# A change to a kernel

A Trainium2 kernel in raw Bass. Each change is traced through the code before it is run; then its result is given, and at the end why.

## The inputs

From the reference program:

~~~python
D_MODEL = 1024
BATCH = 1
SEQ = 128
DEPTH = 4
DEC_BATCH = 1
DEC_SEQ = 128
PAST_LEN = 128
GRID_W = 64
N_MIXERS = 4
N_LAYERS_FOURIER = (DEPTH + 3) // 4
N_LAYERS_NA = (DEPTH + 2) // 4
N_LAYERS_GMLP = (DEPTH + 1) // 4
N_LAYERS_SSD = DEPTH // 4
N_MOD = 6
EPS = 1e-6
NEG_INF = -1e30
FNET_GROUPS = 8
FNET_GROUP_DIM = D_MODEL // FNET_GROUPS
NA_HEADS = 16
NA_HEAD_DIM = D_MODEL // NA_HEADS
NA_WIN_ROWS_MAX = 8
NA_WIN_COLS = 16
NA_COL_BLOCK = 16
NA_COL_BAND = NA_COL_BLOCK + NA_WIN_COLS
CTX_Q_BLOCK = 128
GMLP_CHUNK = 128
GMLP_DFF = 2 * D_MODEL
GMLP_GROUPS = 8
GMLP_GROUP_DIM = GMLP_DFF // GMLP_GROUPS
SSD_D_INNER = 2 * D_MODEL
SSD_HEAD_DIM = 64
SSD_HEADS = SSD_D_INNER // SSD_HEAD_DIM
SSD_GROUPS = 8
SSD_STATE = 128
SSD_CONV = 4
SSD_CHUNK = 128
SSD_CONV_DIM = SSD_D_INNER + 2 * SSD_GROUPS * SSD_STATE
SSD_PROJ = SSD_D_INNER + SSD_CONV_DIM + 2 * SSD_HEADS
MOE_GROUPS = 4
MOE_EXPERTS_PER_GROUP = 4
MOE_EXPERTS = MOE_GROUPS * MOE_EXPERTS_PER_GROUP
~~~

The reference program's inputs, by name, type and shape:

~~~text
x_prompt: float32 [1, 128, 1024]
x_sample: float32 [1, 128, 1024]
cache_k: float32 [1, 1, 16, 128, 64]
cache_v: float32 [1, 1, 16, 128, 64]
state_ssm_fwd: float32 [1, 1, 32, 64, 128]
state_ssm_bwd: float32 [1, 1, 32, 64, 128]
c: float32 [1, 1024]
c_ctx: float32 [1024]
ada_w: float32 [4, 1024, 6144]
ada_b: float32 [4, 6144]
norm1_g: float32 [4, 1024]
norm2_g: float32 [4, 1024]
final_g: float32 [1024]
fnet_w_o: float32 [1, 1024, 1024]
na_w_qkv: float32 [1, 1024, 3072]
na_w_o: float32 [1, 1024, 1024]
na_rpb: float32 [1, 16, 15, 31]
gmlp_w_in: float32 [1, 1024, 4096]
gmlp_g_v: float32 [1, 2048]
gmlp_w_s: float32 [1, 8, 128, 128]
gmlp_b_s: float32 [1, 8, 128]
gmlp_w_out: float32 [1, 2048, 1024]
ssd_w_in: float32 [1, 1024, 6208]
ssd_conv_w: float32 [1, 4, 4096]
ssd_conv_b: float32 [1, 4096]
ssd_a_log: float32 [1, 2, 32]
ssd_dt_bias: float32 [1, 2, 32]
ssd_d_skip: float32 [1, 32]
ssd_g_norm: float32 [1, 2048]
ssd_w_out: float32 [1, 2048, 1024]
moe_w_gr: float32 [4, 1024, 4]
moe_b_gr: float32 [4, 4]
moe_w_er: float32 [4, 1024, 16]
moe_b_er: float32 [4, 16]
moe_w_gate: float32 [4, 16, 1024, 512]
moe_w_up: float32 [4, 16, 1024, 512]
moe_w_down: float32 [4, 16, 512, 1024]
~~~

## The kernel

This version passes the check below. Parts that the changes do not touch are left out, as marked.

~~~python
import numpy as np
import concourse.bass as bass
from concourse import mybir
from contextlib import ExitStack
FP32 = mybir.dt.float32
ALU = mybir.AluOpType
ACT = mybir.ActivationFunctionType
AX = mybir.AxisListType
P = 128
D = 1024
DC = D // P
S = 2
T = S * P
# ... lines 14 to 16 left out
SLOT_COLS = 512
NMOD = 6
HEADS = 16
HD = 64
# ... lines 21 to 25 left out
SG = 8
HPG = 4
# ... lines 28 to 45 left out
    head, after = late_ada(n)
# ... lines 47 to 62 left out
LOADS = [(n, w) for n in range(DEPTH) for w in MIX[n] + MOE]
AT = {nw: k for k, nw in enumerate(LOADS)}
# ... lines 65 to 78 left out
    room, before, use = [None] * len(LOADS), [None] * len(LOADS), [0] * len(LOADS)
    last, uses, entered = {}, [0] * (RING + 3), set()
# ... lines 81 to 99 left out
        last[b] = k
# ... lines 101 to 114 left out
def build(nc, a, o):
    ctx = ExitStack()
    with ctx:
# ... lines 118 to 122 left out
        hid = sb("hid", [P, S, D])
        xn = sb("xn", [P, S, D])
        at = sb("at", [P, DC, T])
        gate = sb("gate", [P, 2, S, D])
# ... lines 127 to 140 left out
        stat = sb("stat", [P, 32])
        outtmp = sb("outtmp", [P, 2, SLOT_COLS])
# ... lines 143 to 152 left out
        arena = sb("arena", [P, ARENA])
# ... lines 154 to 178 left out
        vtok = carve(4096, S, D)
# ... lines 180 to 182 left out
        oT = at
        prob = carve(12288, 3, 512)
        probT = carve(13824, 2, 512)
# ... lines 186 to 213 left out
        psum = ctx.enter_context(nc.psum_tensor("psum", [P, 8, 512], FP32))
        ps = [psum[:, i, :] for i in range(8)]
        def bank(i, *shape):
            v = ps[i][:, :int(np.prod(shape))]
            if len(shape) == 2:
                v = v.rearrange("p (a b) -> p a b", a=shape[0])
            elif len(shape) == 3:
                v = v.rearrange("p (a b c) -> p a b c", a=shape[0], b=shape[1])
            return v
# ... lines 223 to 227 left out
        def slot(k):
            return rooms[ROOM[k]].rearrange("p (c n) -> p c n", c=DC)
        spill_w = [gate[:, 0, :, :].rearrange("p s n -> p (s n)"), acc[:, :, :].rearrange("p s n -> p (s n)")]
# ... lines 231 to 236 left out
        slot_done = sem("slot_done")
# ... lines 238 to 247 left out
        gate_saved, gate_in = sem("gate_saved"), sem("gate_in")
        sq_done, var_ready, rstd_ready, xn_ready = sem("sq_done"), sem("var_ready"), sem("rstd_ready"), sem("xn_ready")
        tr_mm, at_act, at_dve = sem("tr_mm"), sem("at_act"), sem("at_dve")
        o_mm, h_ready = sem("o_mm"), sem("h_ready")
# ... lines 252 to 266 left out
        qk_mm, qk_ev, v_mm, v_ev = sem("qk_mm"), sem("qk_ev"), sem("v_mm"), sem("v_ev")
        kt_mm, kt_ev = sem("ktok_mm"), sem("ktok_ev")
        s_mm, nm_ready, e_ready, p_ready = sem("scores_mm"), sem("nmax_ready"), sem("exp_ready"), sem("prob_ready")
        t_mm, pt_ready, av_mm, ot_ready = sem("probT_mm"), sem("probT_ready"), sem("av_mm"), sem("oT_ready")
# ... lines 271 to 281 left out
        seg_ready, dec_ready, m_ready = sem("seg_ready"), sem("decay_ready"), sem("mix_ready")
        cbw_ready = sem("cbw_ready")
        dtx_ready, yg_mm, y_done = sem("dtx_ready"), sem("yg_mm"), sem("y_done")
        off_ev = sem("off_ev")
        st_out = [sem("states_out_even"), sem("states_out_odd")]
        h0_in = [sem("h0_in_even"), sem("h0_in_odd")]
# ... lines 288 to 294 stand in the diff
            return w[rows0:rows0 + D, cols].rearrange("(c p) n -> p c n", p=P)
        ctx.enter_context(nc.allow_non_contiguous_dma("small constants, weight blocks by rows"))
        block = ctx.enter_context(nc.Block())
        @block.sync
        def _(sp):
            def room_free(k):
                n = LOADS[k][0]
                if BEFORE[k] is not None:
                    sp.wait_ge(slot_done, BEFORE[k] + 1)
                if ROOM[k] >= RING and ISSUE[FIRST_IN[ROOM[k], n]] == k:
                    if ROOM[k] == RING + 2:
                        sp.wait_ge(h_ready, 8 * n + 4)
                    elif n == 1:
                        sp.wait_ge(ot_ready, S * DC)
# ... lines 309 to 313 left out
            def load(k, dst, src):
                room_free(k)
                sp.dma_start(dst, src).then_inc(full[ROOM[k]], 16)
            def dense_of(n, w):
                kind, j = w[0], int(w[1:]) if w != "DT" else 0
                if kind == "O":
                    if n == 0:
                        return block_of(a["fnet_w_o"][0], 0, slice(j * SLOT_COLS, (j + 1) * SLOT_COLS))
                    if n == 1:
                        return block_of(a["na_w_o"][0], 0, slice(j * SLOT_COLS, (j + 1) * SLOT_COLS))
                    w_out = a["gmlp_w_out"] if n == 2 else a["ssd_w_out"]
                    return block_of(w_out[0], j % 2 * D, slice(j // 2 * SLOT_COLS, (j // 2 + 1) * SLOT_COLS))
                src, j = {"Q": (a["na_w_qkv"], j), "I": (a["gmlp_w_in"], j), "X": (a["ssd_w_in"], 4 + j), "Z": (a["ssd_w_in"], j)}[kind]
                return block_of(src[0], 0, slice(j * SLOT_COLS, (j + 1) * SLOT_COLS))
            sp.dma_start(vecs[:, :], a["vecs"]).then_inc(vecs_in, 16)
            for k in ISSUE:
# ... lines 330 to 333 left out
                if k == AT[0, "O0"]:
# ... lines 335 to 338 left out
                if k == 2:
                    sp.dma_start(hid[:, 0, :], a["x_prompt"][0]).then_inc(x_in, 16)
                    sp.dma_start(hid[:, 1, :], a["x_sample"][0]).then_inc(x_in, 16)
                if "." not in w:
                    if w == "DT":
                        load(k, slot(k)[:, :, 0:64], block_of(a["ssd_w_in"][0], 0, slice(2 * D + XBC, 2 * D + XBC + 64)))
                    else:
                        load(k, slot(k), dense_of(n, w))
# ... lines 347 to 350 left out
                else:
                    x, e = (int(v) for v in w[1:].split("."))
                    c = 2 if w[0] == "D" else 4
                    rows = a[{"G": "moe_w_gate", "U": "moe_w_up", "D": "moe_w_down"}[w[0]]][l].rearrange("e (p c) n -> p e c n", p=P)
# ... lines 355 to 360 left out
                if w == f"D{LAST}.1":
                    sp.wait_ge(ov_known, n + 1)
                    flag = sp.value_load(ovi[0:1, 0:1], min_val=0, max_val=1)
                    with sp.If(flag > 0):
                        sp.wait_ge(v_go, 1 * n + 1)
                        with sp.Fori(0, E) as e:
                            for q, wn in enumerate(("moe_w_gate", "moe_w_up", "moe_w_down")):
# ... lines 368 to 372 left out
                                for h in range(2):
                                    c = 4 if q < 2 else 2
                                    dst = spill_w[h].rearrange("p (c n) -> p c n", c=c)
                                    src = rows[:, :, c * h:c * h + c, :].rearrange("o p c n -> p (o c) n")
                                    sp.dma_start(dst, src).then_inc(v_w, 16)
# ... lines 378 to 380 left out
        def _(pool):
            pool.memset(condp[:, :, :], 0.0).then_inc(condp_zero, 1)
            def gate_spread(n, which):
# ... lines 384 to 388 left out
                pool.dma_start(gate[:, which, :, :], gate_rows[n, which].partition_broadcast(P)).then_inc(gate_in, 16)
            for j in range(EG):
                pool.memset(first[:, j:j + 1], float(EG - j)).then_inc(pool_chain, 1)
            for n, l in enumerate(LAYERS):
# ... lines 393 to 395 left out
                if l in small_in:
                    if n:
                        pool.wait_ge(h_ready, 8 * n)
                if l == 1:
# ... lines 400 to 405 left out
                    pool.wait_ge(v_ev, S * 2)
                    pool.dma_start(o["new_cache_v"][0, 0].rearrange("h t d -> t h d"),
                                   vtok[:, 0, :].rearrange("p (h d) -> p h d", h=HEADS)).then_inc(kv_out, 16)
# ... lines 409 to 416 left out
                if l == 3:
# ... lines 418 to 431 left out
                    pool.dma_start(acs_rows, outtmp[:, 0, 0:P]).then_inc(acs_saved, 16)
# ... lines 433 to 472 left out
            pool.wait_ge(slot_done, AT[DEPTH - 1, f"U{LAST - 1}.1"] + 1)
# ... lines 474 to 484 left out
        def _(pe):
            def arrive(k):
                pe.wait_ge(full[ROOM[k]], (32 if ROOM[k] == RING + 2 else 16) * (USE[k] + 1))
# ... lines 488 to 492 left out
            def dense_tok(k, s, dst, src=at, c0=0, nk=DC, start=True, stop=True, cols=SLOT_COLS, wc0=0):
                for c in range(nk):
                    last = nc.tensor.matmul(dst, src[:, c0 + c, s * P:(s + 1) * P], slot(k)[:, wc0 + c, 0:cols],
                                            start=(start and c == 0), stop=(stop and c == nk - 1))
                return last
# ... lines 498 to 506 left out
            def first_map():
                for j in range(2):
                    k = AT[0, f"O{j}"]
                    arrive(k)
                    for s in range(S):
                        last = dense_tok(k, s, ps[out_bank(0, j, s)][:, :], ft)
                        if s == 0:
                            last.then_inc(o_mm, 1)
                    last.then_inc(slot_done, 1)
                    for q in (2 * j, 2 * j + 1):
                        ada_slot(0, f"A0.2.{q}")
            def map_part(n, s, j, kk, src, halves):
                k = AT[n, f"O{j * halves + kk}"]
                arrive(k)
                if n == 2 and s == 0:
                    pe.wait_ge(sp_ev, SG // 2 * (kk + 1))
                last = dense_tok(k, s, ps[out_bank(n, j, s)][:, :], src, kk * DC, DC, kk == 0, kk == halves - 1)
                if s:
                    last.then_inc(slot_done, 1)
                elif kk == halves - 1:
                    last.then_inc(o_mm, 1)
            def scan_map(n, s, j, q):
# ... lines 529 to 531 left out
                if s == 0 and q == 3:
                    last.then_inc(o_mm, 1)
                if s and q % 2:
                    last.then_inc(slot_done, 1)
            def ada_slot(n, w):
# ... lines 537 to 546 left out
                last.then_inc(slot_done, 1)
                if q == QUARTERS - 1:
                    for m in range(4):
                        for g in range(4):
                            hh, i = divmod(l * NMOD * DC + r * 16 + g * 4 + m, 96)
# ... lines 552 to 584 left out
            def stream_logits(n, s):
                pe.wait_ge(at_act, S * (2 * n + 1) + s + 1)
                pe.wait_ge(at_dve, S * (2 * n + 1) + s + 1)
                for r in range(2):
                    for g in range(4):
                        last = nc.tensor.matmul(ps[4][LOGITS * g:LOGITS * (g + 1), s * P:(s + 1) * P], wr[:, LAYERS[n], 4 * r + g, :],
                                                at[:, 4 * r + g, s * P:(s + 1) * P], start=(r == 0), stop=(r == 1))
# ... lines 592 to 595 left out
            def stream_tokens(n, s):
                for h in range(2):
                    for c in range(4):
                        last = nc.tensor.transpose(bank(2 * s + h, 4, P)[:, c, :], at[:, 4 * h + c, s * P:(s + 1) * P], mat("ident"))
# ... lines 600 to 602 left out
            for hh in range(2):
                at0 = VEC_AT["ada_b"][0] + 96 * hh
                last = nc.tensor.transpose(bank(5, 2, P)[0:96, hh, :], vecs[:, at0:at0 + 96], mat("ident"))
# ... lines 606 to 608 left out
            for n, l in enumerate(LAYERS):
# ... lines 610 to 618 left out
                if l == 0:
                    def fourier_rows(u):
                        s, gp = divmod(u, 4)
                        if u >= 2:
                            pe.wait_ge(f1_ev, u - 1)
                        for gi in range(2):
                            last = nc.tensor.matmul(bank(u % 2, 2, 256)[:, gi, :], at[:, 2 * gp + gi, s * P:(s + 1) * P],
# ... lines 626 to 628 left out
                    def fourier_cols(u):
# ... lines 630 to 632 left out
                        for gi in range(2):
                            dst = bank(2 + u % 2, 2, P)[:, gi, :]
                            src = f1[:, u % 2, :].rearrange("p (g x c) -> p g x c", g=2, x=2)
                            nc.tensor.matmul(dst, src[:, gi, 0, :], mat("seq_c"), start=True, stop=False)
                            last = nc.tensor.matmul(dst, src[:, gi, 1, :], mat("seq_ns"), start=False, stop=True)
# ... lines 638 to 640 left out
                            fourier_rows(u)
                        if u >= 1:
                            fourier_cols(u - 1)
                        if u % 2 and u < 8:
                            ada_slot(0, f"A0.1.{u // 2}")
                    ada_turned(0, 1)
# ... lines 647 to 653 stand in the diff
                            for mh in range(2):
                                u = 2 * j + mh
                                if u >= 4:
                                    pe.wait_ge(qk_ev, u - 3)
                                for m in range(2):
                                    last = dense_chan(k, 2 * mh + m, bank(u % 4, 2, T)[:, m, :])
# ... lines 660 to 668 stand in the diff
                    for h in range(2):
                        for c in range(4):
                            last = nc.tensor.transpose(bank(4 + h, 4, P)[:, c, :], kT[:, 4 * h + c, 0:P], mat("ident"))
# ... lines 672 to 678 stand in the diff
                            pe.wait_ge(e_ready, u - 1)
                        dst = psum[:, 2 * (u % 2):2 * (u % 2) + 2, :]
                        for hh in range(2):
                            r = slice(HD * hh, HD * (hh + 1))
                            last = nc.tensor.matmul(dst[:, hh, 0:P], qT[r, j, s * P:(s + 1) * P], kT[r, j, s * P:(s + 1) * P],
                                                    start=True, stop=True)
                            if s:
                                last = nc.tensor.matmul(dst[:, hh, P:2 * P], qT[r, j, P:2 * P], kcT[r, j, :], start=True, stop=True)
                        last.then_inc(s_mm, 1)
# ... lines 688 to 708 stand in the diff
                        last.then_inc(av_mm, 1)
                    U = S * DC
# ... lines 711 to 723 stand in the diff
                elif l == 2:
                    for i, j in enumerate(V_FIRST):
                        k = AT[n, f"I{j}"]
                        arrive(k)
                        for x in range(2):
# ... lines 729 to 734 left out
                            else:
                                last = dense_tok(k, x, ps[u % 4][:, :])
                            last.then_inc(slot_done if x else m_mm, 1)
# ... lines 738 to 751 left out
                    for kk in range(2):
                        for j in range(2):
                            map_part(n, 0, j, kk, uT, 2)
                    for j in range(2):
                        if j:
                            stream_turned(n, 1, 0)
                        for kk in range(2):
                            map_part(n, 1, j, kk, uT, 2)
                else:
                    k = AT[n, "DT"]
                    arrive(k)
                    for s in range(S):
                        last = dense_tok(k, s, ps[4][:, s * 64:(s + 1) * 64], cols=64)
                    last.then_inc(slot_done, 1)
                    for j in range(8):
                        k = AT[n, f"X{j}"]
                        arrive(k)
                        for x in range(2):
# ... lines 770 to 774 left out
                            last.then_inc(slot_done if x else x_mm, 1)
# ... lines 776 to 790 left out
                    def z_half(j, s, half, dst):
                        last = dense_tok(k_z + j, s, dst, c0=half * DC // 2, wc0=half * DC // 2, nk=DC // 2,
                                         start=(half == 0), stop=(half == 1))
                        if half:
                            last.then_inc(slot_done if s else z_mm, 1)
# ... lines 796 to 916 left out
                def pair_rows(x, w, b):
# ... lines 918 to 927 left out
                    last.then_inc(slot_done, 2)
# ... lines 929 to 944 left out
                def down_product(x):
# ... lines 946 to 959 left out
                    last.then_inc(slot_done, 2)
# ... lines 961 to 1034 left out
        def _(act):
# ... lines 1036 to 1040 left out
            A(biasT[0:96, :, :], bank(5, 2, P)[0:96, :, :], ACT.Copy).then_inc(bias_ev, 1)
            def ada_evicted(l, r):
# ... lines 1043 to 1045 left out
                if r == 0:
                    A(adarow[:, :], ps[7][:, :], ACT.Copy).then_inc(ada_ev, 1)
                elif r == 1:
# ... lines 1049 to 1051 left out
                    A(adarow[64:P, :], ps[7][64:P, :], ACT.Copy).then_inc(ada_ev, 1)
                else:
# ... lines 1054 to 1056 left out
                    A(gaterow[64:P, :], ps[7][64:P, :], ACT.Copy).then_inc(ada_ev, 1)
# ... lines 1058 to 1063 left out
            def stream_stats(n, which, s):
                t = 2 * n + which
                if t:
                    act.wait_ge(h_ready, 8 * n + ((2 if n else 3, 4)[s] if which else (-2, 0)[s]))
                if s or t:
                    act.wait_ge(sq_done, S * t + s)
                A(squares[which if n else 1][:, 0, :], hid[:, s, :], ACT.Square, accum_out=stat[:, s:s + 1]).then_inc(sq_done, 1)
                act.wait_ge(var_ready, S * t + s + 1)
                A(stat[:, 4 + s:5 + s], stat[:, 2 + s:3 + s], ACT.Sqrt).then_inc(rstd_ready, 1)
# ... lines 1073 to 1075 left out
            def stream_scaled(n, which, s):
# ... lines 1077 to 1079 left out
                for c in range(4):
                    last = A(at[:, c, s * P:(s + 1) * P], bank(2 * s, 4, P)[:, c, :], ACT.Identity,
# ... lines 1082 to 1086 left out
            def stream_tokens(n, s):
                for h in range(2):
                    act.wait_ge(tok_mm, 4 * n + 2 * s + h + 1)
                    A(xn[:, s, :].rearrange("p (c q) -> p q c", c=DC)[:, h * 64:(h + 1) * 64, :],
                      ps[2 * s + h].rearrange("p (q c) -> p q c", c=DC), ACT.Copy).then_inc(tok_ev, 1)
            for n, l in enumerate(LAYERS):
# ... lines 1093 to 1096 left out
                if l == 0:
                    for u in range(8):
# ... lines 1099 to 1101 left out
                        A(f1[:, u % 2, :], ps[u % 2][:, :], ACT.Copy).then_inc(f1_ev, 1)
                    ada_evicted(0, 1)
                elif l == 1:
                    for u in range(8):
                        j, mh = divmod(u, 2)
                        if mh:
                            act.wait_ge(slot_done, AT[n, f"Q{j}"] + 1)
                        else:
                            act.wait_ge(qk_mm, j + 1)
                        if u < 4:
                            A(qT[:, 2 * u:2 * u + 2, :], bank(u % 4, 2, T), ACT.Copy, scale=HD ** -0.5).then_inc(qk_ev, 1)
                        else:
                            A(kT[:, 2 * u - 8:2 * u - 6, :], bank(u % 4, 2, T), ACT.Copy).then_inc(qk_ev, 1)
                        if mh:
                            late_evicted(n, j)
                    U = S * DC
                    for i in range(U + 2):
                        if i < U:
# ... lines 1120 to 1123 left out
                            for hh in range(2):
                                last = A(prob[:, i % 3, hh * w:(hh + 1) * w], ps[2 * (i % 2) + hh][:, 0:w], ACT.Exp,
                                         bias=nmax[:, i, hh:hh + 1], accum_out=esum[:, i, hh:hh + 1])
                            last.then_inc(e_ready, 1)
                        if i >= 2:
                            v = i - 2
                            act.wait_ge(t_mm, v + 1)
# ... lines 1131 to 1137 stand in the diff
                        j = V_FIRST[i]
                        if x:
                            act.wait_ge(slot_done, AT[n, f"I{j}"] + 1)
                        else:
                            act.wait_ge(m_mm, i + 1)
                        if j < 4:
# ... lines 1144 to 1148 left out
                        if u == 7:
                            act.wait_ge(m_ev, 8)
                            for s in range(S):
                                A(acc[:, :, :].rearrange("p a b -> p (a b)"), vg[:, s, :], ACT.Square,
                                  accum_out=stat[:, 6 + s:7 + s]).then_inc(vsq, 1)
                                act.wait_ge(vsq, s + 1)
                            for s in range(S):
                                act.wait_ge(vvar, s + 1)
                                A(stat[:, 10 + s:11 + s], stat[:, 8 + s:9 + s], ACT.Sqrt).then_inc(vrstd, 1)
                else:
# ... lines 1159 to 1165 left out
                    for u in range(17):
                        if u < 16:
                            j, x = divmod(u, 2)
                            if x:
                                act.wait_ge(slot_done, AT[n, f"X{j}"] + 1)
# ... lines 1171 to 1179 left out
                        if u == 5:
                            act.wait_ge(cum_mm, 1)
                            A(outtmp[:, 0, 0:P], ps[4][:, 0:P], ACT.Copy).then_inc(acs_ready, 1)
                            A(acs[:, :, :], ps[5][:, 128:256].rearrange("p (s h) -> p s h", s=S), ACT.Copy)
# ... lines 1184 to 1187 left out
                    def gate_z(j, s, src):
                        if s:
                            act.wait_ge(slot_done, AT[n, f"Z{j}"] + 1)
# ... lines 1191 to 1196 left out
                    def y_square(s):
# ... lines 1198 to 1200 left out
                        A(at[:, :, :].rearrange("p a b -> p (a b)"), zs[:, s, :], ACT.Square,
                          accum_out=stat[:, 12 + s:13 + s]).then_inc(ysq, 1)
                    def y_root(s):
                        act.wait_ge(yvar, s + 1)
                        A(stat[:, 16 + s:17 + s], stat[:, 14 + s:15 + s], ACT.Sqrt).then_inc(yrstd, 1)
# ... lines 1206 to 1212 left out
                    def operands_copied(u):
# ... lines 1214 to 1217 left out
                        A(xtok[:, u % 4, :], ps[0][:, :], ACT.Copy).then_inc(xt_ev, 1)
                    operands_copied(0)
                    for i in range(S * SG + 1):
                        if i + 1 < S * SG:
                            operands_copied(i + 1)
                        if i < S * SG:
                            act.wait_ge(seg_ready, i + 1)
                            for h in range(HPG):
                                seg = segs[:, i % 2, h * P:(h + 1) * P]
                                hh = i % SG * HPG + h
                                last = A(seg, seg, ACT.Exp, bias=adt[:, i // SG, SH + hh:SH + hh + 1])
                            last.then_inc(dec_ready, 1)
                        if 1 <= i <= SG:
# ... lines 1231 to 1233 left out
                            A(stout[:, (i - 1) % 2, :], ps[4][:, :], ACT.Copy).then_inc(off_ev, 1)
# ... lines 1235 to 1261 left out
                def gathered(x):
                    G = PAIRS * n + x
                    for t in range(2):
                        act.wait_ge(xg_mm, 2 * G + t + 1)
                        A(xg[:, x % 2, 4 * t:4 * t + 4, :], bank(4 + t, 4, P), ACT.Copy).then_inc(xg_ev, 1)
                    act.wait_ge(gt_mm, G + 1)
                    A(ghT[:, x % 3, :], ps[3][:, 0:T], ACT.Copy).then_inc(gt_ev, 1)
                def y_evicted(x):
                    act.wait_ge(slot_done, AT[n, f"D{x}.1"] + 1)
                    A(ysb[:, x % 2, :].rearrange("p (j n) -> p j n", j=2), psum[:, 6:8, :], ACT.Copy).then_inc(y_ev, 1)
                def spilled():
                    with act.Fori(0, E) as e:
                        for s in range(S):
# ... lines 1275 to 1278 left out
                            A(vactT[:, :, :], bank(2, 4, P), ACT.Copy).then_inc(v_t_ev, 1)
# ... lines 1280 to 1282 left out
                for x in range(PAIRS):
                    act.wait_ge(slot_done, AT[n, f"G{x}.1"] + 1)
# ... lines 1285 to 1291 left out
                    A(actT[:, :, :], bank(2, 4, P), ACT.Copy).then_inc(actT_ev, 1)
# ... lines 1293 to 1305 left out
        def _(dve):
            V = nc.vector
            count = [0]
            def link(ins):
                count[0] += 1
                ins.then_inc(dve_chain, 1)
                dve.wait_ge(dve_chain, count[0])
# ... lines 1313 to 1316 left out
            def root_input(col_in, col_out, width, signal):
                link(V.tensor_scalar(stat[:, col_out:col_out + 1], stat[:, col_in:col_in + 1], 1.0 / width, EPS, ALU.mult, ALU.add))
                V.reciprocal(stat[:, col_out:col_out + 1], stat[:, col_out:col_out + 1]).then_inc(signal, 1)
# ... lines 1320 to 1322 left out
            def norm_scale(t, s):
                dve.wait_ge(rstd_ready, S * t + s + 1)
                if t == 2 * len(LAYERS):
                    link(V.tensor_scalar(xn[:, s, :], hid[:, s, :], stat[:, 4 + s:5 + s], None, ALU.mult))
                    dve.wait_ge(finalg_in, 16)
                    V.tensor_tensor(xn[:, s, :], xn[:, s, :], finalg[:, 0, :], ALU.mult).then_inc(fin_ready, 1)
                else:
                    V.tensor_scalar(xn[:, s, :], hid[:, s, :], stat[:, 4 + s:5 + s], None, ALU.mult).then_inc(xn_ready, 1)
            def stream_modulated(n, which, s):
# ... lines 1332 to 1334 left out
                for c in range(4, DC):
                    last = V.tensor_scalar(at[:, c, s * P:(s + 1) * P], bank(2 * s + 1, 4, P)[:, c - 4, :],
                                           gscs[n % 2][:, which, c, s:s + 1], modts[n % 2][:, 3 * which * DC + c, s:s + 1],
                                           ALU.mult, ALU.add)
# ... lines 1339 to 1342 left out
            def modulation(l, r):
# ... lines 1344 to 1346 left out
                    dve.wait_ge(at_act, S * 2 * (l - 1))
                cols = (slice(0, 16), slice(24, 32), slice(32, 40))[r]
                V.tensor_copy(modt[:, cols, :], bank(6, NMOD * DC, S)[:, cols, :]).then_inc(mod_ready, 1)
                if r != 1:
                    w = r // 2
                    dve.wait_ge(mod_ready, 3 * l + r + 1)
# ... lines 1353 to 1376 stand in the diff
                        parts_copied(n, 0)
                    if j == 1:
                        norm_root(t, s)
                        dve.wait_ge(h_ready, 8 * n + i + 1)
                        norm_scale(t, s)
            def first_of_max(vals, m, tmp, onehot, signal=None):
# ... lines 1383 to 1390 left out
            def route(n, l):
# ... lines 1392 to 1395 left out
                link(V.tensor_tensor(rlog[:, :, :], bank(5, S, NR), rbias[:, l, :].unsqueeze(1).to_broadcast([P, S, NR]), ALU.add))
# ... lines 1397 to 1402 left out
                link(V.tensor_reduce(R(5), rsel[:, :, :, :].rearrange("p s g e -> p s e g"), AX.X, ALU.add))
# ... lines 1404 to 1408 left out
                link(V.scalar_tensor_tensor(R(10), R(9), -4.0, R(7), ALU.mult, ALU.add))
                link(V.tensor_reduce(one(4), R(10), AX.X, ALU.max))
                first_of_max(R(10), one(4), R(8), R(11))
                link(V.tensor_tensor(R(12), R(9), R(11), ALU.add))
# ... lines 1413 to 1415 left out
                link(V.tensor_reduce(one(1), R(2), AX.X, ALU.add))
                link(V.tensor_reduce(one(5), R(13), AX.X, ALU.add))
# ... lines 1418 to 1425 left out
                link(V.scalar_tensor_tensor(place[:, :, :], posr[:, 0:S, :], 1.0, sel16[:, :, :], ALU.add, ALU.mult))
# ... lines 1427 to 1442 left out
            for n, l in enumerate(LAYERS):
                if n == 0:
# ... lines 1445 to 1448 left out
                    V.tensor_reduce(fold[:, :], mat("ident").rearrange("p (g i) -> p i g", g=P // LOGITS), AX.X, ALU.add).then_inc(fold_ready, 1)
# ... lines 1450 to 1452 left out
                if l == 0:
                    for u in range(8):
                        s, gp = divmod(u, 4)
                        dve.wait_ge(f2_mm, u + 1)
                        V.tensor_copy(ft[:, 2 * gp:2 * gp + 2, s * P:(s + 1) * P], bank(2 + u % 2, 2, P)).then_inc(ft_ready, 1)
                    modulation(0, 1)
                    add_mixer(n, [AT[n, "O0"], AT[n, "O1"]])
                    modulation(0, 2)
                elif l == 1:
                    dve.wait_ge(small_in[1], 48)
# ... lines 1463 to 1475 stand in the diff
                    U = S * DC
                    for i in range(U + 4):
                        if i < U:
                            s, j = divmod(i, DC)
                            dve.wait_ge(s_mm, i + 1)
                            sc = psum[:, 2 * (i % 2):2 * (i % 2) + 2, 0:P * (1 + s)]
                            if s:
                                link(V.tensor_tensor(sc[:, :, 0:P], sc[:, :, 0:P], rpb[:, 2 * j:2 * j + 2, :], ALU.add))
                            V.tensor_reduce(nmax[:, i, :], sc, AX.X, ALU.max, negate=True).then_inc(nm_ready, 1)
                        if 1 <= i <= U:
                            v = i - 1
                            w = P * (1 + v // DC)
                            dve.wait_ge(e_ready, v + 1)
                            link(V.reciprocal(rsum[:, v, :], esum[:, v, :]))
                            pr = prob[:, v % 3, 0:2 * w].rearrange("p (h k) -> p h k", h=2)
                            V.tensor_tensor(pr, pr, rsum[:, v, :].unsqueeze(2).to_broadcast([P, 2, w]), ALU.mult).then_inc(p_ready, 1)
                        if i >= 4:
# ... lines 1493 to 1501 stand in the diff
                    for s in range(S):
                        dve.wait_ge(vsq, s + 1)
                        root_input(6 + s, 8 + s, GDFF, vvar)
                    for s in range(S):
                        dve.wait_ge(vrstd, s + 1)
                        V.tensor_scalar(vg[:, s, :], vg[:, s, :], stat[:, 10 + s:11 + s], None, ALU.mult).then_inc(vn_ready, 1)
                    dve.wait_ge(small_in[2], 32)
                    gv = vec("gv")
                    for g in range(SG):
                        dve.wait_ge(sp_mm, g + 1)
                        for ci in range(2):
                            c = 2 * g + ci
                            link(V.scalar_tensor_tensor(
                                gt[:, ci, :].rearrange("p (s t) -> p s t", s=S),
                                bank(g % 4, 2, T)[:, ci, :].rearrange("p (s t) -> p s t", s=S), gv[:, c:c + 1],
                                bs[:, g, :].unsqueeze(1).to_broadcast([P, S, P]), ALU.mult, ALU.add))
                            last = V.tensor_tensor(uT[:, c, :], uT[:, c, :], gt[:, ci, :], ALU.mult)
                        last.then_inc(sp_ev, 1)
                    add_mixer(n, [AT[n, "O1"], AT[n, "O3"]])
                else:
                    dve.wait_ge(slot_done, AT[n, "DT"] + 1)
# ... lines 1523 to 1526 left out
                    link(V.tensor_tensor(W2(0), bank(4, S, 64), both(0), ALU.add))
                    V.scalar_tensor_tensor(W(1), W(0), -1.0, W(0), ALU.mult, ALU.min).then_inc(dt_abs, 1)
                    dve.wait_ge(dt_exp, 1)
                    V.tensor_scalar(W(3), W(2), 1.0, None, ALU.add).then_inc(dt_abs, 1)
                    dve.wait_ge(dt_abs, 2)
                    link(V.tensor_scalar(W(5), W(3), -1.0, None, ALU.add))
                    link(V.tensor_scalar(W(6), W(5), 0.0, None, ALU.is_equal))
                    link(V.tensor_tensor(W(5), W(5), W(6), ALU.add))
                    link(V.reciprocal(W(5), W(5)))
                    dve.wait_ge(dt_ln, 1)
                    link(V.tensor_tensor(W(4), W(4), W(6), ALU.add))
                    link(V.tensor_tensor(W(4), W(4), W(5), ALU.mult))
                    link(V.tensor_tensor(W(4), W(4), W(2), ALU.mult))
                    link(V.scalar_tensor_tensor(W(7), W(0), 0.0, W(4), ALU.max, ALU.add))
# ... lines 1541 to 1543 left out
                    for u in range(16):
# ... lines 1545 to 1547 left out
                        for tap, (o0, i0, w) in ((0, (2, 0, P - 2)), (1, (1, 0, P - 1)), (3, (0, 1, P - 1))):
                            for m in range(2):
# ... lines 1550 to 1552 left out
                                last = V.scalar_tensor_tensor(x[:, :, o0:o0 + w], src[:, :, i0:i0 + w], cw[:, tap * 32 + c:tap * 32 + c + 1],
                                                              x[:, :, o0:o0 + w], ALU.mult, ALU.add)
# ... lines 1555 to 1567 left out
                    def group_operands(u):
# ... lines 1569 to 1573 left out
                        for h in range(HPG):
                            hh = g * HPG + h
# ... lines 1576 to 1579 left out
                        for h in range(HPG):
                            hh = g * HPG + h
# ... lines 1582 to 1587 left out
                    def group_gated(u):
# ... lines 1589 to 1594 left out
                        if s == 1:
                            for d in range(2):
                                cols = slice(d * 256, (d + 1) * 256)
# ... lines 1598 to 1626 left out
                def activated(x):
                    dve.wait_ge(sg_ready, PAIRS * n + x + 1)
                    dve.wait_ge(slot_done, AT[n, f"U{x}.1"] + 1)
# ... lines 1630 to 1634 left out
                def add_rows(x, i):
                    G = PAIRS * n + x
                    s, j = divmod(i, 2)
                    cols = slice(j * 512, (j + 1) * 512)
                    dve.wait_ge(out_mm, 4 * G + i + 1)
                    V.tensor_tensor(outtmp[:, j, :], ps[row_bank(x, i)][:, :], gate[:, 1, s, cols], ALU.mult).then_inc(out_scaled, 1)
# ... lines 1641 to 1644 left out
                    last.then_inc(h_ready if x == LAST else out_added, 1)
                def spilled():
                    V.memset(stat[:, 28:29], 0.0).then_inc(v_go, 1)
# ... lines 1648 to 1666 left out
                dve.wait_ge(gate_in, 16 * (2 * n + 2))
# ... lines 1668 to 1692 left out
                dve.wait_ge(h_ready, 8 * n + 6)
# ... lines 1694 to 1696 left out
                dve.wait_ge(h_ready, 8 * (n + 1))
# ... lines 1698 to 1748 left out
~~~

## The check

Each version is built for the chip and then run in the instruction-level simulator with its race detector on. The run must end, and the outputs must be finite and agree with the reference within bounds. A version can fail by a data race, a semaphore race, a deadlock, NaN or inf, wrong values, a read of memory that it has not written, or a refusal by the build. The simulator fills memory that was never written with NaN and refuses most reads of bytes that still belong to an earlier tile.

## Change 1, to the kernel above

~~~diff
--- before.py
+++ after.py
@@ -288,7 +288,7 @@
         ysq, yvar, yrstd, yt_mm, yt_ev = sem("y_sq"), sem("y_var"), sem("y_rstd"), sem("yT_mm"), sem("yT_ready")
         kv_out, fin_ready, fin_out = sem("kv_out"), sem("fin_ready"), sem("fin_out")
         def out_bank(n, j, s):
-            return (((4, 5), (2, 3)), ((4, 5), (6, 3)), ((4, 5), (6, 3)), ((5, 6), (7, 3)))[n][j][s]
+            return (((4, 5), (2, 3)), ((5, 4), (7, 3)), ((4, 5), (6, 3)), ((5, 6), (7, 3)))[n][j][s]
         def row_bank(x, i):
             return {LAST - 1: (4, 5, 0, 1), LAST: (2, 3, 4, 5)}.get(x, (6, 7, 1, 2))[i]
         def block_of(w, rows0, cols):
@@ -647,7 +647,7 @@
                     pe.wait_ge(ft_ready, 8)
                     first_map()
                 elif l == 1:
-                    for j in range(6):
+                    for j in range(5):
                         k = AT[n, f"Q{j}"]
                         arrive(k)
                         if j < 4:
@@ -660,9 +660,8 @@
                                 last.then_inc(slot_done if mh else qk_mm, 1)
                         else:
                             for s in range(S):
-                                b = 2 * (j - 4) + s
-                                pe.wait_ge(qk_ev, 5 + b)
-                                last = dense_tok(k, s, ps[b][:, :])
+                                pe.wait_ge(qk_ev, 5 + s)
+                                last = dense_tok(k, s, ps[s][:, :])
                                 last.then_inc(slot_done if s else v_mm, 1)
                         ada_after(n, j)
                     pe.wait_ge(mod_ready, 3 * (n + 1))
@@ -672,7 +671,36 @@
                         last.then_inc(kt_mm, 1)
                     pe.wait_ge(small_in[1], 48)
                     pe.wait_ge(kt_ev, 2)
-                    pe.wait_ge(v_ev, 4)
+                    pe.wait_ge(v_ev, 2)
+                    pe.wait_ge(qk_ev, 8)
+                    def second_values(x):
+                        k = AT[n, "Q5"]
+                        s, c = divmod(x, DC)
+                        if x == 0:
+                            arrive(k)
+                        last = nc.tensor.matmul(ps[5 + 2 * s][:, :], at[:, c, s * P:(s + 1) * P], slot(k)[:, c, :],
+                                                start=(c == 0), stop=(c == DC - 1))
+                        if c == DC - 1:
+                            last.then_inc(slot_done if s else v_mm, 1)
+                    def first_stream_map(x):
+                        j, c = divmod(x, DC)
+                        k = AT[n, f"O{j}"]
+                        if x == 0:
+                            pe.wait_ge(ot_ready, DC)
+                            pe.wait_ge(v_ev, 4)
+                        if c == 0:
+                            arrive(k)
+                        last = nc.tensor.matmul(ps[out_bank(n, j, 0)][:, :], oT[:, c, 0:P], slot(k)[:, c, :],
+                                                start=(c == 0), stop=(c == DC - 1))
+                        if c == DC - 1:
+                            last.then_inc(o_mm, 1)
+                    def filler(i, part):
+                        x = 3 * i + part
+                        if x < 2 * DC:
+                            second_values(x)
+                        x = 3 * (i - 12) + part
+                        if 0 <= x < 2 * DC:
+                            first_stream_map(x)
                     def scores(u):
                         s, j = divmod(u, DC)
                         if u >= 2:
@@ -688,21 +716,23 @@
                     def prob_transposes(u):
                         s, j = divmod(u, DC)
                         pe.wait_ge(p_ready, u + 1)
-                        if u >= 2:
-                            pe.wait_ge(pt_ready, u - 1)
+                        if u >= 1:
+                            pe.wait_ge(pt_ready, u)
                         for b in range(2 * (1 + s)):
-                            last = nc.tensor.transpose(bank(4 + u % 2, 4, P)[:, b, :],
+                            last = nc.tensor.transpose(bank(4, 4, P)[:, b, :],
                                                        prob[:, u % 3, b * P:(b + 1) * P], mat("ident"))
                         last.then_inc(t_mm, 1)
                     def weighted_values(u):
                         s, j = divmod(u, DC)
                         pe.wait_ge(pt_ready, u + 1)
-                        if u >= 2:
-                            pe.wait_ge(ot_ready, u - 1)
+                        if u >= 1:
+                            pe.wait_ge(ot_ready, u)
+                        if u == 4:
+                            pe.wait_ge(v_ev, 4)
                         pT = probT[:, u % 2, :].rearrange("p (b q) -> p b q", b=4)
                         for hh in range(2):
                             cols = slice((2 * j + hh) * HD, (2 * j + hh + 1) * HD)
-                            dst = ps[6 + u % 2][HD * hh:HD * (hh + 1), 0:P]
+                            dst = ps[6][HD * hh:HD * (hh + 1), 0:P]
                             last = nc.tensor.matmul(dst, vtok[:, s, cols], pT[:, hh * (1 + s), :], start=True, stop=(s == 0))
                             if s:
                                 last = nc.tensor.matmul(dst, vctx[:, 0, cols], pT[:, 2 * hh + 1, :], start=False, stop=True)
@@ -711,13 +741,14 @@
                     for i in range(U + 3):
                         if i < U:
                             scores(i)
+                        filler(i, 0)
                         if 2 <= i <= U + 1:
                             prob_transposes(i - 2)
+                        filler(i, 1)
                         if i >= 3:
                             weighted_values(i - 3)
+                        filler(i, 2)
                     pe.wait_ge(ot_ready, U)
-                    map_part(n, 0, 0, 0, oT, 1)
-                    map_part(n, 0, 1, 0, oT, 1)
                     map_part(n, 1, 0, 0, oT, 1)
                     stream_turned(n, 1, 0)
                     map_part(n, 1, 1, 0, oT, 1)
@@ -1131,7 +1162,7 @@
                             if v >= 2:
                                 act.wait_ge(av_mm, v - 1)
                             w = 2 * P * (1 + v // DC)
-                            A(probT[:, v % 2, 0:w], ps[4 + v % 2][:, 0:w], ACT.Copy).then_inc(pt_ready, 1)
+                            A(probT[:, v % 2, 0:w], ps[4][:, 0:w], ACT.Copy).then_inc(pt_ready, 1)
                 elif l == 2:
                     for u in range(16):
                         i, x = divmod(u, 2)
@@ -1353,24 +1384,28 @@
                     g = vec("g1" if w == 0 else "g2")[:, l * DC:(l + 1) * DC]
                     V.scalar_tensor_tensor(gscs[l % 2][:, w, :, :], modt[:, (3 * w + 1) * DC:(3 * w + 2) * DC, :], 1.0,
                                            g.unsqueeze(2).to_broadcast([P, DC, S]), ALU.add, ALU.mult).then_inc(gsc_ready, 1)
-            def add_mixer(n, k_last):
+            def mixer_add(n, i, k_last):
+                s, j = divmod(i, 2) if n else (i % 2, i // 2)
+                if s:
+                    dve.wait_ge(slot_done, k_last[j] + 1)
+                else:
+                    dve.wait_ge(o_mm, 2 * n + j + 1)
+                if i == 0:
+                    dve.wait_ge(gate_in, 16 * (2 * n + 1))
+                cols = slice(j * 512, (j + 1) * 512)
+                if n == 3:
+                    dve.wait_ge(yrstd, s + 1)
+                    link(V.scalar_tensor_tensor(outtmp[:, i % 2, :], ps[out_bank(n, j, s)][:, :], stat[:, 16 + s:17 + s], gate[:, 0, s, cols],
+                                                ALU.mult, ALU.mult))
+                else:
+                    link(V.tensor_tensor(outtmp[:, i % 2, :], ps[out_bank(n, j, s)][:, :], gate[:, 0, s, cols], ALU.mult))
+                V.tensor_tensor(hid[:, s, cols], hid[:, s, cols], outtmp[:, i % 2, :], ALU.add).then_inc(h_ready, 1)
+            def add_mixer(n, k_last, added=0):
                 t = 2 * n + 1
                 for i in range(2 * S):
                     s, j = divmod(i, 2) if n else (i % 2, i // 2)
-                    if s:
-                        dve.wait_ge(slot_done, k_last[j] + 1)
-                    else:
-                        dve.wait_ge(o_mm, 2 * n + j + 1)
-                    if i == 0:
-                        dve.wait_ge(gate_in, 16 * (2 * n + 1))
-                    cols = slice(j * 512, (j + 1) * 512)
-                    if n == 3:
-                        dve.wait_ge(yrstd, s + 1)
-                        link(V.scalar_tensor_tensor(outtmp[:, i % 2, :], ps[out_bank(n, j, s)][:, :], stat[:, 16 + s:17 + s], gate[:, 0, s, cols],
-                                                    ALU.mult, ALU.mult))
-                    else:
-                        link(V.tensor_tensor(outtmp[:, i % 2, :], ps[out_bank(n, j, s)][:, :], gate[:, 0, s, cols], ALU.mult))
-                    V.tensor_tensor(hid[:, s, cols], hid[:, s, cols], outtmp[:, i % 2, :], ALU.add).then_inc(h_ready, 1)
+                    if i >= added:
+                        mixer_add(n, i, k_last)
                     if n and i == 2:
                         stream_modulated(n, 1, 0)
                     if n and i == 3:
@@ -1463,13 +1498,12 @@
                     link(V.tensor_tensor(rpb, rpb, mat("na_mask").unsqueeze(1).to_broadcast([P, HEADS, P]), ALU.add))
                     modulation(n, 1)
                     modulation(n, 2)
-                    for j in range(2):
-                        for s in range(S):
-                            if s:
-                                dve.wait_ge(slot_done, AT[n, f"Q{4 + j}"] + 1)
-                            else:
-                                dve.wait_ge(v_mm, j + 1)
-                            V.tensor_copy(vtok[:, s, j * 512:(j + 1) * 512], ps[2 * j + s][:, :]).then_inc(v_ev, 1)
+                    for s in range(S):
+                        if s:
+                            dve.wait_ge(slot_done, AT[n, "Q4"] + 1)
+                        else:
+                            dve.wait_ge(v_mm, 1)
+                        V.tensor_copy(vtok[:, s, 0:512], ps[s][:, :]).then_inc(v_ev, 1)
                     for h in range(2):
                         dve.wait_ge(kt_mm, h + 1)
                         V.tensor_copy(xn[:, 0, h * 512:(h + 1) * 512], ps[4 + h][:, :]).then_inc(kt_ev, 1)
@@ -1493,9 +1527,18 @@
                             v = i - 4
                             s, j = divmod(v, DC)
                             dve.wait_ge(av_mm, v + 1)
-                            V.tensor_copy(oT[:, j, s * P:(s + 1) * P], ps[6 + v % 2][:, 0:P]).then_inc(ot_ready, 1)
+                            V.tensor_copy(oT[:, j, s * P:(s + 1) * P], ps[6][:, 0:P]).then_inc(ot_ready, 1)
+                        if i in (3, 5):
+                            s = (i - 3) // 2
+                            if s:
+                                dve.wait_ge(slot_done, AT[n, "Q5"] + 1)
+                            else:
+                                dve.wait_ge(v_mm, 2)
+                            V.tensor_copy(vtok[:, s, 512:1024], ps[5 + 2 * s][:, :]).then_inc(v_ev, 1)
+                        if i in (16, 18):
+                            mixer_add(n, (i - 16) // 2, [AT[n, "O0"], AT[n, "O1"]])
                     dve.wait_ge(kv_out, 32)
-                    add_mixer(n, [AT[n, "O0"], AT[n, "O1"]])
+                    add_mixer(n, [AT[n, "O0"], AT[n, "O1"]], 2)
                 elif l == 2:
                     modulation(n, 1)
                     modulation(n, 2)
~~~

### Trace

**Step 1. Hunks in order.**
- `out_bank`, n=1: was ((4,5),(6,3)), now ((5,4),(7,3)). Stream 0 uses banks 5 and 7, stream 1 uses 4 and 3.
- PE Q loop: `range(6)` becomes `range(5)`. Q4 goes to `ps[s]`, and `ada_after(1, 5)` is dropped.
- PE waits: `v_ev` 4 becomes 2, and `qk_ev` 8 is added after the K transposes. New `second_values` (banks 5, 7; reads `at`), `first_stream_map` (banks 5, 7; reads `oT`) and `filler`.
- PE transposes use bank 4 only and `weighted_values` bank 6 only, each with a stronger wait. The fillers are placed and two `map_part` calls removed.
- ACT: `probT` is copied from bank 4.
- DVE: `mixer_add` is split out, with `added=2`.
- DVE: Q4 copies first; `oT` from bank 6; Q5 copies at i=3 and 5; mixer adds at i=16 and 18.

**Step 2. Q4 banks.** Units u=4, 5 left banks 0, 1, evicted at `qk_ev` 5 and 6. `pe.wait_ge(qk_ev, 5 + s)` gives 5 and 6. Scores use banks 0 to 3. `v_ev` 2 frees banks 0 and 1, and the added `qk_ev` 8 frees 2 and 3 before `scores(0)`.

**Step 3. Which wait now covers the K transposes?** They read `kT[:, 4 * h + c, 0:P]`. Chunks 4 to 7 are written by ACT at u=6, 7, that is `qk_ev` 7 and 8. The old loop reached `qk_ev` 5+3=8 before them. The new loop reaches only 6, and the new wait for 8 stands after the transposes. What remains between is `pe.wait_ge(mod_ready, 3 * (n + 1))`, value 6. That comes from DVE's `modulation(1, 2)`, which needs the layer's last ada rows to be evicted by ACT and turned by PE. ACT calls `late_evicted(n, j)` after each odd u, so j=3 comes after the u=7 `kT` copy, in a strict FIFO. If the last eviction sits at j=3, the chain u=7 copy, ada eviction, turned rows, `mod_ready` 6 covers the read. If it sits at j=2 or earlier, chunks 6 and 7 are unordered. The bodies of `late_ada` and `late_evicted` are left out. Late evictions offered after each of Q0 to Q3 suggest that the last quarter falls at j=3, so this stays an open risk with a likely cover.

**Step 4. Does dropping `ada_after(1, 5)` lose work?** PE waits `mod_ready` 6 after the loop, so a product or turn at j=5 would be missed and hang. ACT evicts late rows only for j of 0 to 3, so slots after Q5 would have no printed eviction. The body is left out; nothing printed needs j=5.

**Step 5. Q5 inside attention: `oT = at`.** Is the input overwritten before it is read? x=3i+part, so stream 0 (x=0..7) is read in trips 0 to 2 and stream 1 (x=8..15) in trips 2 to 5. The first `oT` write needs `av_mm` 1 from `weighted_values(0)`, trip 3, and it touches stream 0 columns only. Stream 1 columns are first written for v=8, after PE trip 11. The Trainium skill's TensorE page says matmuls start and complete in program order, so `av_mm` covers both reads.

**Step 6. Banks 5 and 7 for Q5.** Bank 5 held the second K transposes, and `kt_ev` 2 frees it. Bank 7 held ada rows, finished before `mod_ready` 6. Interleaved scores, transposes and values use banks 0 to 4 and 6. The PSUM page confines a first matmul's bit clearing to its own bank and quadrants, so the open group in 5 or 7 survives.

**Step 7. The V copies.** DVE i=3 waits `v_mm` 2: x=7, PE trip 2. DVE i=5 waits Q5's `slot_done`: x=15, first filler of trip 5. `weighted_values(0..3)` read columns 0 to 511, written at `v_ev` 1; u=4 waits `v_ev` 4 for the rest. Pool's `v_ev` 4 still means all four copies.

**Step 8. Single banks: any cycle?** Transpose u waits `pt_ready` u, so u-1 has been copied out. ACT makes that copy in trip u+1, needing `t_mm` u from PE trip u+1. Weighted u (PE trip u+3) waits `ot_ready` u, made by DVE at i=u+3. DVE's earlier waits there are `s_mm` u+4 (PE trip u+3, ahead of the wait), `e_ready` u+3 and `av_mm` u (PE trip u+2). Last trip: u=15 at PE 18 needs `ot_ready` 15 from DVE i=18, whose mixer add follows that copy. No cycle.

**Step 9. First stream's map.** x=3(i-12)+part runs over trips 12 to 17. `ot_ready` 8 is made at DVE i=11, so all eight chunks of `oT[:, c, 0:P]` exist. `v_ev` 4 frees banks 5 and 7. `o_mm` becomes 3 at PE 14 and 4 at the first filler of PE 17; DVE waits for them at i=16 and i=18. `slot_done` stays with the stream 1 maps, so its order is Q5, O0, O1.

**Step 10. Could O0 or O1 fail to arrive by trip 12?** For an extra room SP may wait `ot_ready` 16. If O0 or O1, or a load issued ahead of them, took such a room, PE would hang in the first stream's map. `ROOM` and `ISSUE` are left out; `FIRST_IN` and that wait read as early loads for the experts. Not decidable from the print.

**Step 11. Bank 4 with stream 1's output.** `stream_logits` for stream 0 writes `ps[4]`. It waits `at_dve`, incremented by `stream_modulated(n, 1, 0)`, which DVE issues after the i=2 add has read bank 4. That read is linked. Before the map, bank 4's last `probT` copy precedes `ot_ready` 16.

**Step 12. Early `h_ready`.** `h_ready` 10 now precedes the `kv_out` wait. DVE's `xn` overwrite in `norm_scale` stays in `add_mixer`, after that wait. ACT may square stream 0 into `squares[1][:, 0, :]` sooner, with V's last product or the cache DMA still live. Its definition is left out. Reusing index 0 for stream 1 would spoil the normalised stream 0 if it were `xn`, so `xn` is unlikely. With `added=2`, trips 0 and 1 skip the adds but keep the `norm_root` for stream 0.

**Step 13. Weighing.** Every printed bank, count and wait closes except where bodies are left out. The riskiest access is the transposes' read of `kT` chunks 4 to 7, closed by `pe.wait_ge(mod_ready, 3 * (n + 1))` if the last ada eviction follows u=7. A data race there ranks first among the failures, then a hang through load order. A pass is the forecast.

Verdict before the run: it passes the check (chance of passing: 71 in 100).

### Result

The version failed with a data race.

~~~text
RaceCondition: Single-core race (core 0)
READ(arena) without proper synchronization with prior op WRITE(arena) which is Activation instruction #117, but this READ is only synchronized with Activation instructions through #116.
Prior Instruction I-7792 : ACT Activation wait:S[qk_mm]>=4 out=[dt.float32@arena_set+3072:[[15616, 128], [1, 512]]] in=[dt.float32@psum_set+1024:[[4096, 128], [1, 512]], 0, 1, 0] func=ActivationFunctionType.Copy  update:S[qk_ev]++1
Current Instruction I-2764 :  PE Matmult out=[dt.float32@psum_set+2560:[[4096, 128], [1, 128]]] in=[dt.float32@mats_set:[[1536, 128], [1, 128]], dt.float32@arena_set+3072:[[15616, 128], [1, 128]]] start_tensor_calc=True stop_tensor_calc=True is_transpose=True tile_size=(128, 128) tile_position=(0, 0) 
~~~

## Trying a fix

Step 3 found this. Its uncovered eviction is ACT's #117, waiting `qk_mm` 4, hence u=6 into `kT` chunk 4; the PE transpose reads that at h=1, c=0, into bank 5. Moving `qk_ev` 8 ahead of the loop covers u=6 and u=7.

~~~diff
--- before.py
+++ after.py
@@ -666,4 +666,5 @@
                         ada_after(n, j)
                     pe.wait_ge(mod_ready, 3 * (n + 1))
+                    pe.wait_ge(qk_ev, 8)
                     for h in range(2):
                         for c in range(4):
@@ -673,5 +674,4 @@
                     pe.wait_ge(kt_ev, 2)
                     pe.wait_ge(v_ev, 2)
-                    pe.wait_ge(qk_ev, 8)
                     def second_values(x):
                         k = AT[n, "Q5"]
~~~

All eight Q and K evictions now precede the transposes, and the same wait still covers the scores. ACT needs only products issued before it, so it adds no cycle. A second fault may have been hidden: the left-out `squares` could overlap values or probabilities still read when `h_ready` reaches 10 before `kv_out`, or a load ordered ahead of O0 or O1 could wait for `ot_ready` 16. Those two keep the odds moderate. Chance of passing: 68 in 100.

The patched version failed with a data race.

~~~text
RaceCondition: Single-core race (core 0)
WRITE(arena) without proper synchronization with prior op READ(arena) which is PE instruction #1398, but this WRITE is only synchronized with PE instructions through #1397.
Prior Instruction I-3026 :  PE Matmult wait:S[oT_ready]>=15 out=[dt.float32@psum_set+3072:[[4096, 64], [1, 128]]] in=[dt.float32@arena_set+14336:[[15616, 128], [1, 128]], dt.float32@arena_set+6016:[[15616, 128], [1, 64]]] start_tensor_calc=True stop_tensor_calc=False tile_size=(128, 64) tile_position=(0, 0) 
Current Instruction I-7904 : ACT Activation wait:S[sq_done]>=6 out=[dt.float32@arena_set+5376:[[15616, 128], [1, 1024]], dt.float32@stat_set:[[32, 128], [1, 1]]] in=[dt.float32@hid_set:[[2048, 128], [1, 1024]], 0, 1, 0] func=ActivationFunctionType.Square  update:S[sq_done]++1
~~~

### A second try, on top of the first

The first race is gone; another that it hid now shows. ACT's Square writes arena columns 5376 to 6399 and its `sq_done` 6 is S * t + s with t=3, s=0: `stream_stats(1, 1, 0)`. PE #1398 reads 64 columns from 6016. With `vtok` at 4096, these are stream 1 values 896 to 959, so `weighted_values(15)`. The change made `h_ready` 10 at DVE i=18, where the last read known finished is v=14, `av_mm` 15. Formerly every `av_mm` wait preceded that count. Step 12 named this hazard but rated it unlikely. ACT must wait for `av_mm` 16 before the square. Placing that wait in `stream_stats` keeps the early mixer adds. The cache DMA reads `vtok` only at 4096 to 5119, outside the overlap.

~~~diff
--- before.py
+++ after.py
@@ -1097,4 +1097,6 @@
                 if t:
                     act.wait_ge(h_ready, 8 * n + ((2 if n else 3, 4)[s] if which else (-2, 0)[s]))
+                if n == 1 and which:
+                    act.wait_ge(av_mm, S * DC)
                 if s or t:
                     act.wait_ge(sq_done, S * t + s)
~~~

`av_mm` ends at 16, and PE completes in order, so the wait covers all of PE's reads of `vtok` and likely of any context operand under columns 6144 to 6399. ACT has already made `pt_ready` 16, and `ot_ready` 15 precedes the second early add, so no cycle arises. A left-out consumer of an early `h_ready` or a moved bank in the expert part could still race; most printed users wait for later counts. Chance of passing: 80 in 100.

The patched version passed the check.

The run confirms both waits together; the patched version was not run on a chip. Both cure their races. `qk_ev` 8 also holds the h=0 transposes, whose chunks 0 to 3 need only 6. The second wait removes only the overlap of ACT's square with the last weighted values, which was the race itself; the early adds stay. In the last cause "rated it unlikely" is false: step 12 called only `xn` unlikely as the buffer. What lies above `vtok` was guessed at.

## Why change 1 failed

Before the change, Q5's `pe.wait_ge(qk_ev, 5 + b)` rose to 8 ahead of the K transposes. The change cuts it to `5 + s`, at most 6, and the `mod_ready` chain does not reach the later copies. `qk_ev` is incremented by the copies themselves, so 8 means that all eight completed.

The rule comes from the messages and the Trainium skill's architecture page: engines run independently and only a semaphore orders them. Nothing stops PE on a chip from reading old `kT`, so harm is possible there (not run).

The second fault follows the same rule: a count raised by an engine's compute instructions vouches only for that engine's own compute up to that count and for what that engine had waited for. The old `add_mixer` stood after DVE's whole attention loop, whose trip i=19 waits `av_mm` 16, so `h_ready` 10 carried the end of every PE read of `vtok`. Made in trip 18, it no longer does. PE completes its matmuls in program order, so `av_mm` 16 covers them all.

The trace in hindsight. Step 3 found the exact pair, then went wrong in treating `pe.wait_ge(mod_ready, 3 * (n + 1))` as a "likely cover". It guessed, from evictions offered after each of Q0 to Q3, that the last ada eviction follows u=7; the first message shows that the cover ends before the u=6 copy. Printed code showed the danger: the waits on `qk_ev` itself stop at 6, while the new wait for 8 stands below the reads that need it. Step 13 ranked this race first among the failures but rested the forecast of a pass on the same guess.

Step 3 also miscounted: with the last eviction at j=2, just after u=5, chunks 4 to 7 are unordered, not only 6 and 7.

Step 12 was right to suspect the early `h_ready` 10: ACT's square did run into values that V's last product still reads. It then asked only whether the buffer was `xn` and left `vtok` open. That the last `av_mm` wait falls one trip after the second early add could be counted from the print; where `squares` lies could not. The hangs that steps 4 and 10 left open did not occur in the patched version.

To carry over. When a change removes, lowers or moves a wait, as by dropping a loop trip, find every later access that the wait covered, and check that another wait stands before that access. A wait on another semaphore covers it only if its chain of increments is shown to come after the earlier access that it must follow. When a change makes a signal earlier, list what its producer had waited for before and no longer has, and check each consumer against that list.
